# A change to a kernel

A Trainium2 kernel in raw Bass. Each change is traced through the code before it is run; then its result is given, and at the end why.

## The inputs

From the reference program:

~~~python
D_MODEL = 1024
BATCH = 1
SEQ = 256
DEPTH = 2
N_MEM = 256
D_FF = 2816
EPS = 1e-6
GLA_HEADS = 4
GLA_DK = D_MODEL // 2 // GLA_HEADS
GLA_DV = D_MODEL // GLA_HEADS
GLA_GATE_RANK = 16
GLA_GATE_TAU = 16.0
GLA_CHUNK = 64
MLA_HEADS = 8
MLA_Q_RANK = 384
MLA_KV_RANK = 256
MLA_NOPE = 128
MLA_ROPE = 64
MLA_DV = 128
ROPE_BASE = 10000.0
Q_BLOCK = 128
MEM_HEADS = 4
MEM_DH = 128
MEM_Q_WIDTH = MEM_HEADS * MEM_DH
MIX_WIDTH = D_MODEL + MEM_Q_WIDTH
GLA_WIDTHS = (GLA_HEADS * GLA_DK, GLA_HEADS * GLA_DK, GLA_HEADS * GLA_DV,
              GLA_GATE_RANK, GLA_HEADS * GLA_DV, MEM_Q_WIDTH)
GLA_IN = sum(GLA_WIDTHS)
GLA_SPLITS = tuple(int(c) for c in np.cumsum(GLA_WIDTHS)[:-1])
MLA_WIDTHS = (MLA_Q_RANK, MLA_KV_RANK, MLA_ROPE, MEM_Q_WIDTH)
MLA_IN = sum(MLA_WIDTHS)
MLA_SPLITS = tuple(int(c) for c in np.cumsum(MLA_WIDTHS)[:-1])
N_GLA = (DEPTH + 1) // 2
N_MLA = DEPTH // 2
DEPTH_2 = 1
D_MIX = D_MODEL
D_LRU = D_MIX // 2
LRU_HEADS = 8
CONV_WIDTH = 4
LRU_C = 8.0
def setup_inputs(seed=0):
    out = dict(first_inputs(seed))
    for name, value in second_inputs(seed + 1).items():
        if name != "x":
            out[name + "_2"] = value
    return out
def setup_inputs(seed=0):
    import zlib
    import numpy as np
    out = dict(_drawn_inputs(seed))
    spreads = {}
    factors = {'ffn1_norm': 3.083,
     'ffn2_norm': 3.936,
     'mem_norm': 7.709,
     'memq_norm': 8.0,
     'memk_norm': 8.0,
     'gla_out_norm': 4.093,
     'mla_q_norm': 8.0,
     'mla_kv_norm': 8.0,
     'mla_qn_norm': 8.0,
     'mla_qr_norm': 8.0,
     'mla_kn_norm': 8.0,
     'mla_kr_norm': 8.0,
     'norm1_g_2': 4.01,
     'conv_b_2': 3.542,
     'lru_ba_f_2': 29.041,
     'lru_bx_f_2': 27.014,
     'lru_ba_b_2': 33.028,
     'lru_bx_b_2': 21.443,
     'norm2_g_2': 4.974,
     'normf_g_2': 22.856}
    for name, (base, spread) in spreads.items():
        noise = np.random.default_rng([zlib.crc32(name.encode()), seed]).standard_normal(out[name].shape)
        drawn = base * np.exp(spread * noise) if base else spread * noise
        out[name] = __import__('jax').numpy.asarray(drawn.astype(out[name].dtype))
    for name, factor in factors.items():
        out[name] = (out[name] * factor).astype(out[name].dtype)
    return out
~~~

## The kernel

This version passes the check below. Parts that the changes do not touch are left out, as marked.

~~~python
from contextlib import ExitStack
import concourse.bass as bass
from concourse import mybir
import numpy as np
ALU = mybir.AluOpType
ACT = mybir.ActivationFunctionType
AX = mybir.AxisListType
F32 = mybir.dt.float32
F32R = mybir.dt.float32r
BF16 = mybir.dt.bfloat16
I32 = mybir.dt.int32
P = 128
D = 1024
KD = D // P
T = 256
TT = T // P
FF = 2816
EPS = 1e-6
HALF = 512
CW = 256
NCH = FF // CW
# ... lines 22 to 34 left out
NE, CAP, FE = 16, 32, 2048
NJ = P // CAP
SLOT = 2048
# ... lines 38 to 41 left out
def _pack(names):
    at = 0
    for name, n in names:
        VROW[name] = at
        at += n
    return at
# ... lines 48 to 89 left out
def program(nc, A, out):
    ctx = ExitStack()
    with ctx:
        def sem(name):
            return ctx.enter_context(nc.semaphore(name))
        def place(name, n):
            at = -(-nc.sbuf_base // 32) * 32
            return ctx.enter_context(nc.sbuf_tensor(name, [P, n], F32)), at
        ARENA = 18304
        bulk, bulk_at = place("bulk", 10 * SLOT + ARENA)
        keep, keep_at = place("keep", 52736 - 10 * SLOT - ARENA)
        wring = bulk[:, 0:10 * SLOT]
        arena = bulk[:, 10 * SLOT:]
        wall = bulk[:, 0:12 * SLOT]
        top = [0]
        def words(n):
            at = top[0]
            top[0] += n
            assert top[0] <= keep.shape[1]
            return keep[:, at:at + n]
        xT = words(KD * T).rearrange("p (k t) -> p k t", k=KD)
# ... lines 111 to 117 stand in the diff
        cst = words(NCONST)
        ident, ones = cst[:, C_ID:C_ID + P], cst[:, C_ONES:C_ONES + P]
        blk, rotm = cst[:, C_BLK:C_BLK + P], cst[:, C_ROT:C_ROT + P]
        causal, gmask = cst[:, C_CAUSAL:C_CAUSAL + P], cst[:, C_GMASK:C_GMASK + P].bitcast(I32)
        mean = cst[:, C_MEAN:C_MEAN + P]
        iota, pidx, epsc = cst[:, C_IOTA:C_IOTA + CAP], cst[:, C_PIDX:C_PIDX + 1], cst[:, C_EPS:C_EPS + 1]
        vec = words(NVA + NVB)
        lam8 = words(8)
        small = words(256)
        rrow = words(T)
# ... lines 128 to 145 stand in the diff
        def vcol(name, i=0):
            base = VROW[name] + (NVA if name in ("ba_f", "bx_f", "lam_f", "ba_b", "bx_b", "lam_b") else 0)
            return vec[:, base + i:base + i + 1]
        ps = ctx.enter_context(nc.psum_tensor("ps", [P, 8, HALF], F32))
        def bank(b):
            return ps[:, b, :]
        ybank = ps[:, 4:8, :].rearrange("p (t h) n -> p t h n", t=TT)
        def yT(k):
            return ps[:, 4 + k // 2, (k % 2) * T:(k % 2 + 1) * T]
# ... lines 155 to 173 left out
        gain2_loaded = sem("gain2_loaded")
        gu_ready = [sem("gu_ready0"), sem("gu_ready1")]
        dn_ready = [sem("dn_ready0"), sem("dn_ready1")]
        gu_used = sem("gu_used")
        dn_used = sem("dn_used")
        gu_hi = sem("gu_hi")
        dn_hi = sem("dn_hi")
# ... lines 181 to 186 stand in the diff
        hid_hi = sem("hid_hi")
        hid_ready = sem("hid_ready")
        y_done = sem("y_done")
        x_ready = sem("x_ready")
        mix_ready = [sem(f"mix_ready{i}") for i in range(MIX_SLOTS)]
        mix_hi = sem("mix_hi")
        mix_split = sem("mix_split")
# ... lines 194 to 206 left out
        sum_done = sem("sum_done")
# ... lines 208 to 279 left out
        def out_of(name):
            _, _, eng, n = where[name]
# ... lines 282 to 418 left out
        slot_no = {k: n for n, k in enumerate(mix_slots)}
# ... lines 420 to 462 left out
        for n, key in enumerate(mix_slots):
# ... lines 464 to 473 left out
            kind, i = hi_home[split_no[key]]
            return slot(i) if kind == "ring" else view(i, SLOT)
        def view(off, n):
            assert off + n <= ARENA
            return arena[:, off:off + n]
        def flat(ap):
# ... lines 480 to 486 stand in the diff
            return view((9232, 0)[1 - b if f == 3 else b] + i * SLOT, SLOT)
        catT = v3(0, CAT, T)
        catT_hi = v3(3072, CAT, T)
        memH = v3(15376, KD, T)
        mk = v3(3072, EH, T)
        mv = v3(4096, TT, MEMW)
        qm = v3(5120, EH, T)
        sqb = v3(6144, 2, HALF)
        rsb = v3(7168, 4, HALF)
        pT = v3(8192, 2, 2 * T)
        pp = memT.rearrange("p k t -> p (k t)").rearrange("p (b t m) -> p b t m", b=4, t=TT)
        q_T, k_T = v3(9216, GH, T), v3(10240, GH, T)
        bcum, gt1 = v3(11264, GH, T), v3(12288, GH, T)
        qe, ke, kdec, qi = v3(13312, GH, T), v3(14336, GH, T), v3(15360, GH, T), v3(16384, GH, T)
# ... lines 501 to 504 left out
        v_rows = ffnbuf.rearrange("p (t c) -> p t c", t=TT)
        r_rows = xn
        o_rows = xnT.rearrange("p k t -> p (k t)").rearrange("p (t c) -> p t c", t=TT)
# ... lines 508 to 512 left out
        cq, ckv, krt = v3(9216, 3, T), v3(9984, 2, T), view(10496, T)
        qn_T, qr_T = v3(10752, MH, T), v3(12800, MH // 2, T)
        kn_T = v3(13824, MH, T)
        rope_t = view(17424, 2 * T)
        tmp = v3(16384, 2, HALF)
        mv_rows = ffnbuf.rearrange("p (t c) -> p t c", t=TT)
        mixT = v3(0, KD, T)
        la_, lb_ = v3(2048, CT, T), v3(3072, CT, T)
        hf, hb = v3(4096, CT, T), v3(5120, CT, T)
        lr, li = v3(6160, CT, T), v3(7184, CT, T)
        ul = view(8208, CT * 260).rearrange("p (c t) -> p c t", c=CT)
        conv = v3(9248, CT, T)
        gel = v3(10272, CT, T)
        four = v3(11296, CT, T)
# ... lines 527 to 530 left out
        XT = v3(E0, KD, NE * CAP)
        SG = v3(E0 + 4096, TT, NE * CAP)
        S1 = v3(E0 + 5120, TT, NE * CAP)
        xn_hi = memhat.rearrange("p k t -> p (k t)").rearrange("p (t d) -> p t d", t=TT)
        xe = v3(E0 + 6144, KD, CAP)
        sge = v3(E0 + 6400, TT, P)
        pe_T = v3(E0 + 6656, TT, P)
# ... lines 538 to 540 left out
        eout = v3(E0 + 8448, 2, HALF)
        aff = v3(E0 + 9472, TT, NE)
# ... lines 543 to 547 left out
        slot_rows = v3(E0 + 10656, TT, NE)
# ... lines 549 to 552 left out
        def after(eng, used, f, c):
            if isinstance(c, int) and c < 2 and f != 2:
                if f:
                    eng.wait_ge(used, NCH * f)
            else:
                eng.wait_ge(used, NCH * f + c - 1)
# ... lines 559 to 568 left out
        def _(sp):
# ... lines 570 to 673 left out
            sp.wait_ge(dn_used, NFFN * NCH)
# ... lines 675 to 688 left out
        def y_waits(n):
            last = {1: (dn_used, NCH), 2: (wout_used, CAT // 2), 3: (dn_used, 2 * NCH), 4: (dn_used, 3 * NCH),
                    5: (wout_used, CAT), 6: (dn_used, 4 * NCH), 7: (wout_used, CAT + KD // 2)}[n]
# ... lines 692 to 716 left out
        piece_no = {p[0]: i for i, p in enumerate(pieces)}
# ... lines 718 to 731 left out
        def stat(at, h, i):
            return small[:, at + 8 * h + i:at + 8 * h + i + 2]
        def head_scale(causal_):
            return float(NOPE + ROPE) ** -0.5 if causal_ else float(EDH) ** -0.5
        def lru_bufs(dr):
            if dr == 0:
                return lr, li, la_, lb_
            return xnT[:, 0:CT, :], xnT[:, CT:KD, :], memhat[:, 0:CT, :], memhat[:, CT:KD, :]
        @block.tensor
        def _(pe):
# ... lines 742 to 746 left out
            def fed(n, b):
                pe.wait_ge(xnT_dve, 4 * n + b + 1)
            def mean_square(n, to):
                pe.wait_ge(sum_done, n + 1)
                return pe.matmul(to[:, 0:T], mean, sq[:, 0:T], start=True, stop=True)
            def zero_y():
                for b in range(4, 8):
                    pe.matmul(bank(b), zero_bf[0:1, 0:P], zero_bf[0:1, :], start=True, stop=False,
                              skip_group_check=True)
            def ffn(f):
                n, p = (0, 2, 3, 5)[f], PAR[f]
                q = 1 - p
                def terms(b, i, j, k):
# ... lines 760 to 806 stand in the diff
                    w_l, w_h = [hi(s).rearrange("p (j n) -> p j n", j=2) for s in (slot(3 * b + 2), w_hi(f, b, 2))]
                    for d in range(KD):
                        for j in range(2):
                            wl, wh = [w[:, j, d * P:(d + 1) * P] for w in (w_l, w_h)]
                            h_h, h_l = hi(hid)[:, b, j, :], hi(hid_lo)[:, b, j, :]
                            for m, (w_, h_) in enumerate(((wh, h_h), (wh, h_l), (wl, h_h))):
                                ins = pe.matmul(yT(d), w_, h_, start=(first and d % 2 == j == m == 0),
                                                stop=(last and j == 1 and m == 2), skip_group_check=True)
# ... lines 815 to 827 left out
                gate_up(NCH - 1, p)
                down(NCH - 2, q)
                down(NCH - 1, p, last=True)
# ... lines 831 to 848 left out
            def weights(key, k=KD):
                pe.wait_ge(mix_split, split_no[key] + 1)
                return [hi(s).rearrange("p (k n) -> p k n", k=k) for s in (mix_hi_part(key), mslot(key))]
            XNT, MEM = (hi(xnT), hi(xT_lo)), (hi(memH), hi(memT))
            def turned_split(name, w, c0, src):
                y = tbank(name)[:, 0:T]
                for k in range(KD):
                    w_h, w_l = w[0][:, k, c0:c0 + P], w[1][:, k, c0:c0 + P]
                    pe.matmul(y, w_h, src[0][:, k, :], start=(k == 0), stop=False)
                    pe.matmul(y, w_h, src[1][:, k, :], start=False, stop=False)
                    ins = pe.matmul(y, w_l, src[0][:, k, :], start=False, stop=(k == KD - 1))
                return ins
            def rows_split(name, w, src, t):
                y = tbank(name)[:, 0:CW]
                for k in range(KD):
                    x_h, x_l = [part[:, k, t * P:(t + 1) * P] for part in src]
                    pe.matmul(y, x_h, w[0][:, k, :], start=(k == 0), stop=False)
                    pe.matmul(y, x_h, w[1][:, k, :], start=False, stop=False)
# ... lines 867 to 881 left out
            def piece(name):
                _, sq, _, vals, m, _ = pieces[piece_no[name]]
# ... lines 884 to 890 left out
            def heads(kind, scores, values, between=None):
                tag, n, causal_, _, _, before = kind
                for i in range(n + 3):
# ... lines 894 to 909 left out
                    if i >= 3:
# ... lines 911 to 913 left out
                        for mt in range(TT):
                            q0 = P if causal_ and mt else 0
                            ins = pe.matmul(tbank(f"{tag}.pv{h}")[:, q0:T], values[:, mt, h * P:(h + 1) * P],
                                            pT[:, h % 2, mt * T + q0:(mt + 1) * T], start=(mt == 0), stop=(mt == 1),
                                            skip_group_check=True)
# ... lines 919 to 949 left out
            def project_out():
                for n, s in enumerate(WOUT2):
# ... lines 952 to 955 left out
                    for d in range(KD):
                        for j in range(2):
                            ins = pe.matmul(yT(d), w[:, j, d * P:(d + 1) * P], mixT[:, 2 * s + j, :],
                                            start=(n == 0 and d % 2 == j == 0), stop=(n == 3 and j == 1),
                                            skip_group_check=True)
# ... lines 961 to 1015 left out
            for t in range(TT):
                pe.wait_ge(*out_of(f"kd{t}"))
                pe.wait_ge(*out_of(f"v3{t}"))
# ... lines 1019 to 1144 left out
            for k in range(KD):
                if k % 2 == 0:
                    fed(6, k // 2)
                for i in range(CT):
                    w_h, w_l = [part[:, k, (i % 2) * P:(i % 2 + 1) * P] for part in wl[i // 2]]
# ... lines 1150 to 1176 left out
            for i in range(CT):
                begin(f"fb{i}")
                pe.wait_ge(*out_of(f"fa{i}1"))
                for cs in range(2):
                    for t in range(TT):
                        at = 2 * P + (2 * cs + t) * T
# ... lines 1183 to 1197 left out
            pe.wait_ge(sum_done, 8)
            for t in range(TT):
                ins = pe.matmul(tbank("R7")[:, t:t + 1], sq[:, t * P:(t + 1) * P], mean[:, 0:1], start=(t == 0), stop=True,
                                skip_group_check=True)
# ... lines 1202 to 1232 left out
            def expert(e):
# ... lines 1234 to 1262 left out
                for i in range(8, 12):
# ... lines 1264 to 1266 left out
                    for h in range(2):
                        for c in range(4):
                            ins = pe.matmul(ps[c * CAP:(c + 1) * CAP, 2 + h, :],
# ... lines 1270 to 1275 left out
                for t in range(TT):
                    for h in range(2):
                        ins = pe.matmul(ybank[:, t, h, :], pe_T[:, t, :], eout[:, h, :], start=False, stop=False,
                                        skip_group_check=True)
# ... lines 1280 to 1286 left out
        def _(act):
# ... lines 1288 to 1292 left out
            def feed(n, late=True):
                gname, g0 = GAINS[n]
                for b in range(4):
                    act.wait_ge(x_ready, 4 * n + b + 1)
                    if late:
                        for k in (2 * b, 2 * b + 1):
                            ins = act.activation(hi(xnT)[:, k, :], xT[:, k, :], ACT.Copy, scale=vcol(gname, g0 + k))
                        ins.then_inc(xnT_act, 1)
                    squares(b)
            def squares(b):
                act.activation(sq[:, b * 2 * T:(b + 1) * 2 * T], flat(xT[:, 2 * b:2 * b + 2, :]),
                               ACT.Square).then_inc(nsq_done, 1)
            def root(of):
                act.activation(rrow, of, ACT.Sqrt, bias=epsc).then_inc(r_root, 1)
            def feed_normed(n):
                gname, g0 = GAINS[n]
                for b in range(4):
                    act.wait_ge(xs_done, 4 * (1, 4).index(n) + b + 1)
                    for k in (2 * b, 2 * b + 1):
                        ins = act.activation(hi(xnT)[:, k, :], xs[:, k, :], ACT.Copy, scale=vcol(gname, g0 + k))
                    ins.then_inc(xnT_act, 1)
            def split_gu(f, c, b):
                gu_landed(act, f, c, b)
                after(act, gu_used, f, c)
                for i in range(2):
                    act.activation(hi(w_hi(f, b, i)), slot(3 * b + i), ACT.Copy).then_inc(gu_hi, 1)
            def split_dn(f, c, b):
                dn_landed(act, f, c, b)
                after(act, dn_used, f, c)
                act.activation(hi(w_hi(f, b, 2)), slot(3 * b + 2), ACT.Copy).then_inc(dn_hi, 1)
            def split_mix(key):
                n = split_no[key]
                mslot_landed(act, key)
                if key in (("memkv0", 2), ("memkv1", 2)):
                    act.wait_ge(dn_used, (NCH, 3 * NCH)[key[0] == "memkv1"] - 1)
                if hi_before[n] is not None:
                    mix_slot_free(act, hi_before[n])
                act.activation(hi(mix_hi_part(key)), mslot(key), ACT.Copy).then_inc(mix_hi, 1)
            def split_ahead(key):
                after_next = SPLIT_AFTER.get(key)
                if after_next is not None:
                    split_mix(after_next)
            def split_cat(L, first, last):
                for s in WOUT[L][first:last]:
                    act.activation(hi(catT_hi)[:, 2 * s:2 * s + 2, :], catT[:, 2 * s:2 * s + 2, :],
                                   ACT.Copy).then_inc(cat_hi, 1)
# ... lines 1339 to 1345 stand in the diff
                    for t in range(TT):
                        act.activation(memT[:, 4 * t:4 * t + 4, :], mem_rows[:, t, :], ACT.Square,
                                       accum_out=small[:, 18 + t:19 + t]).then_inc(mem_ssq, 1)
                    act.wait_ge(const_loaded, 16)
                act.wait_ge(rsum_done, f + 1)
                root(bank(4)[:, 0:T])
                if f == 0:
# ... lines 1353 to 1360 stand in the diff
                    if gu:
                        split_gu(f, c + 2, b)
                    if dn:
                        split_dn(f, c + 1, 1 - b)
                chunk(0, p)
                chunk(1, q)
# ... lines 1367 to 1369 left out
                chunk(NCH - 3, p)
                chunk(NCH - 2, q, gu=False)
                chunk(NCH - 1, p, gu=False, dn=False)
# ... lines 1373 to 1377 left out
            def evac(name, dst, src=None, func=ACT.Copy, **kw):
# ... lines 1379 to 1383 left out
            def mem_kv(L, n):
# ... lines 1385 to 1392 left out
                for s in range(2):
                    split_ahead((f"memkv{L}", 2 + s))
                    for t in range(TT):
                        evac(f"mv{L}.{s}{t}", mv[:, t, s * CW:(s + 1) * CW])
            def piece_squares(name):
                i = piece_no[name]
                _, sq, _, vals, _, _ = pieces[i]
                if i >= 2:
                    act.wait_ge(tile_done, done(pieces[i - 2][0]))
                n = vals[0][0].shape[-1]
                for j, (v, _) in enumerate(vals):
                    ins = act.activation(sq[:, j * n:(j + 1) * n], v, ACT.Square)
                ins.then_inc(sq_done, 1)
            def piece_log(name):
                i = piece_no[name]
                _, _, rs, vals, _, inv = pieces[i]
                n = vals[0][0].shape[-1]
# ... lines 1410 to 1412 left out
            def piece_root(name):
                _, _, rs, vals, _, _ = pieces[piece_no[name]]
                n = vals[0][0].shape[-1]
# ... lines 1416 to 1427 left out
            def heads(kind, between={}):
                tag, n, causal_, _, at, before = kind
                for i in range(n + 2):
                    if (i, 0) in between:
                        between[i, 0]()
                    if i < n:
                        act.wait_ge(mx_done, before + i + 1)
                        for t in range(TT):
                            m = (t + 1) * P if causal_ else T
                            ins = act.activation(pp[:, i % 4, t, 0:m], tbank(f"{tag}.sc{i}")[:, t * T:t * T + m], ACT.Exp,
                                                 bias=stat(at, i, 2)[:, t:t + 1], scale=head_scale(causal_),
# ... lines 1439 to 1442 left out
                    if i >= 2:
# ... lines 1444 to 1446 left out
                        if causal_:
                            act.activation(pT[:, h % 2, 0:T], bk[:, 0:T], ACT.Copy)
                            act.activation(pT[:, h % 2, 3 * P:4 * P], bk[:, 3 * P:4 * P], ACT.Copy).then_inc(act_out, 1)
                        else:
                            act.activation(pT[:, h % 2, :], bk, ACT.Copy).then_inc(act_out, 1)
# ... lines 1452 to 1460 left out
            act.activation(hi(w_hi(0, 0, 0)), slot(0), ACT.Copy).then_inc(gu_hi, 1)
            gu_landed(act, 0, 0, 0)
            act.activation(hi(w_hi(0, 0, 1)), slot(1), ACT.Copy).then_inc(gu_hi, 1)
# ... lines 1464 to 1470 left out
            act.activation(hi(alow_hi), alow_w, ACT.Copy).then_inc(alow_high, 1)
# ... lines 1472 to 1518 left out
            act.activation(r_rows, r_rows, ACT.Silu).then_inc(r_silu, 1)
# ... lines 1520 to 1651 left out
            for t in range(TT):
                act.wait_ge(*out_of(f"xr{2 * t + 1}"))
                act.activation(hi(xn_hi)[:, t, :], x[:, t, :], ACT.Copy, scale=rcol[:, t:t + 1]).then_inc(xn_high, 1)
# ... lines 1655 to 1657 left out
            def expert(e):
                act.wait_ge(moe_used, 12 * e + 4)
                act.activation(esilu, bank(0), ACT.Silu).then_inc(es_done, 1)
                act.wait_ge(tr_done, 2 * e + 1)
                act.activation(ehT, bank(0), ACT.Copy).then_inc(hT_ready, 1)
# ... lines 1663 to 1665 left out
                act.activation(eout[:, 0, :], bank(2), ACT.Copy).then_inc(eo_act, 1)
# ... lines 1667 to 1676 left out
        def _(dve):
# ... lines 1678 to 1682 left out
            def low(n, b, of):
                gname, g0 = GAINS[n]
                dve.wait_ge(xnT_act, 4 * n + b + 1)
                for k in (2 * b, 2 * b + 1):
                    ins = dve.scalar_tensor_tensor(out=hi(xT_lo)[:, k, :], in0=of[:, k, :], scalar=vcol(gname, g0 + k),
                                                   in1=as32(xnT)[:, k, :], op0=ALU.mult, op1=ALU.subtract)
                ins.then_inc(xnT_dve, 1)
            def take(n, b, factor):
                xs_, y_ = xT[:, 2 * b:2 * b + 2, :], ps[:, 4 + b, :].rearrange("p (k t) -> p k t", k=2)
# ... lines 1692 to 1694 left out
                else:
                    dve.wait_ge(*y_waits(n)[b])
                    dve.scalar_tensor_tensor(out=xs_, in0=y_, scalar=factor, in1=xs_, op0=ALU.mult,
                                             op1=ALU.add).then_inc(x_ready, 1)
# ... lines 1699 to 1704 left out
            def inverse(n):
                dve.wait_ge(r_root, n + 1)
                return dve.reciprocal(rrow, rrow)
            def normed(n):
                inverse(n).then_inc(dve_out, 1)
                dve.wait_ge(*out_of(f"R{n}"))
                for b in range(4):
                    dve.tensor_tensor(xs[:, 2 * b:2 * b + 2, :], xT[:, 2 * b:2 * b + 2, :],
                                      rrow.unsqueeze(1).broadcast_to([P, 2, T]), ALU.mult).then_inc(xs_done, 1)
                for b in range(4):
                    low(n, b, xs)
            def split_gu(f, c, b):
                for i in range(2):
                    dve.wait_ge(gu_hi, (c + NCH * f) * 2 + i + 1)
                    dve.tensor_tensor(hi(slot(3 * b + i)), slot(3 * b + i), as32(w_hi(f, b, i)), ALU.subtract).then_inc(gu_split, 1)
            def split_dn(f, c, b):
                dve.wait_ge(dn_hi, c + NCH * f + 1)
                dve.tensor_tensor(hi(slot(3 * b + 2)), slot(3 * b + 2), as32(w_hi(f, b, 2)), ALU.subtract).then_inc(dn_split, 1)
            def add_rows(factor, waits):
                for t in range(TT):
                    dve.wait_ge(*waits[t])
                    for h in range(2):
                        xs = x[:, t, h * HALF:(h + 1) * HALF]
                        ins = dve.scalar_tensor_tensor(out=xs, in0=ybank[:, t, h, :], scalar=factor, in1=xs,
                                                       op0=ALU.mult, op1=ALU.add)
                    ins.then_inc(x_ready, 1)
            def split_mix(key):
                dve.wait_ge(mix_hi, split_no[key] + 1)
                dve.tensor_tensor(hi(mslot(key)), mslot(key), as32(mix_hi_part(key)), ALU.subtract).then_inc(mix_split, 1)
# ... lines 1734 to 1737 left out
            def split_cat(L, first, last):
                for n in range(first, last):
# ... lines 1740 to 1742 left out
                    dve.tensor_tensor(hi(catT)[:, 2 * s:2 * s + 2, :], c, as32(catT_hi)[:, 2 * s:2 * s + 2, :],
                                      ALU.subtract).then_inc(cat_split, 1)
            def lambdas():
                dve.wait_ge(lam_exp, 1)
                y, s_, s2, pl = small[:, 20:28], small[:, 200:208], small[:, 208:216], small[:, 216:224]
                link(dve.tensor_scalar(s_, y, 2.0, None, ALU.add))
# ... lines 1749 to 1751 left out
                link(dve.tensor_scalar(pl, s2, 1.0 / 17, 1.0 / 15, ALU.mult, ALU.add))
                for n in (13, 11, 9, 7, 5, 3, 1):
                    link(dve.tensor_tensor(pl, pl, s2, ALU.mult))
                    link(dve.tensor_scalar(pl, pl, 1.0 / n, None, ALU.add))
                link(dve.tensor_tensor(pl, pl, s_, ALU.mult))
                link(dve.tensor_scalar(pl, pl, -2.0, None, ALU.mult))
                link(dve.scalar_tensor_tensor(out=pl, in0=vec[:, NVA + 16:NVA + 24], scalar=0.0, in1=pl, op0=ALU.min,
                                              op1=ALU.add))
                dve.tensor_scalar(lam8, pl, LRU_C, None, ALU.mult).then_inc(lam_done, 1)
# ... lines 1761 to 1783 stand in the diff
                        split_gu(f, c + 2, b)
                    if dn:
                        split_dn(f, c + 1, 1 - b)
                chunk(0, p)
                chunk(1, q)
                if f == 3:
# ... lines 1790 to 1793 left out
                chunk(NCH - 3, p)
                chunk(NCH - 2, q, gu=False)
                chunk(NCH - 1, p, gu=False, dn=False)
# ... lines 1797 to 1814 left out
            def mem_kv(L, n):
# ... lines 1816 to 1821 left out
                for s in range(2):
                    split_ahead((f"memkv{L}", 2 + s))
                    for t in range(TT):
                        evac(f"mv{L}.{s}{t}", mv[:, t, s * CW:(s + 1) * CW])
            def norm_pieces(names):
                for name in names:
                    i = piece_no[name]
                    _, _, rs, vals, _, _ = pieces[i]
                    dve.wait_ge(rs_done, i + 1)
                    for v, gain in vals:
                        ins = dve.scalar_tensor_tensor(out=v, in0=v, scalar=gain, in1=rs[:, 0:v.shape[-1]],
                                                       op0=ALU.mult, op1=ALU.mult)
                    ins.then_inc(nrm_done, 1)
            def heads(kind, between={}):
                tag, n, causal_, cat0, at, before = kind
                for i in range(n + 3):
                    if i < n:
                        bk = tbank(f"{tag}.sc{i}")
                        dve.wait_ge(tile_done, done(f"{tag}.sc{i}"))
                        if causal_:
                            diag = bk.rearrange("p (a c) -> p a c", c=P)[:, 0:4:3, :]
                            link(dve.tensor_tensor(diag, diag, causal.unsqueeze(1).broadcast_to([P, 2, P]), ALU.add))
                            dve.tensor_reduce(stat(at, i, 0)[:, 0:1], bk[:, 0:P], AX.X, ALU.max, negate=True)
                            link(dve.tensor_reduce(stat(at, i, 0)[:, 1:2], bk[:, T:2 * T], AX.X, ALU.max, negate=True))
                        else:
                            link(dve.tensor_reduce(stat(at, i, 0), bk.rearrange("p (a c) -> p a c", c=T), AX.X, ALU.max,
                                                   negate=True))
                        dve.tensor_scalar(stat(at, i, 2), stat(at, i, 0), head_scale(causal_), None,
# ... lines 1850 to 1852 left out
                    if 1 <= i <= n:
                        h = i - 1
                        dve.wait_ge(*out_of(f"{tag}.sc{h}"))
                        link(dve.reciprocal(stat(at, h, 6), stat(at, h, 4)))
                        for t in range(TT):
                            m = (t + 1) * P if causal_ else T
                            pr = pp[:, h % 4, t, 0:m]
                            ins = dve.tensor_scalar(pr, pr, stat(at, h, 6)[:, t:t + 1], None, ALU.mult)
# ... lines 1861 to 1875 left out
            dve.tensor_tensor(hi(alow_w), alow_w, as32(alow_hi), ALU.subtract).then_inc(alow_split, 1)
# ... lines 1877 to 1884 left out
            for h in range(GH):
                name = f"la{h}"
                if where[name][2] == "dve":
                    dve.wait_ge(tile_done, done(name))
                    dve.tensor_scalar(gt1[:, h, :], tbank(name)[:, 0:T], vcol("gla_b", h), None,
                                      ALU.add).then_inc(dve_out, 1)
# ... lines 1891 to 1897 left out
            dve.tensor_tensor(f1.rearrange("p (c s) -> p c s", s=GC), cv,
                              cv[:, :, GC // 2 - 1:GC // 2].broadcast_to([P, GH * T // GC, GC]),
                              ALU.subtract).then_inc(g_diff, 2)
            dve.tensor_tensor(flat(kdec).rearrange("p (c s) -> p c s", s=GC),
                              cv[:, :, GC - 1:GC].broadcast_to([P, GH * T // GC, GC]), cv,
                              ALU.subtract).then_inc(g_diff, 1)
# ... lines 1904 to 1936 left out
            def states(n):
                for hp in range(2):
                    name = f"u{n}{hp}"
                    dve.wait_ge(tile_done, done(name))
                    if n == 0:
                        dve.wait_ge(dn_used, NCH)
# ... lines 1943 to 1993 left out
            def squares(name):
                i = piece_no[name]
                _, sq_, _, vals, _, _ = pieces[i]
# ... lines 1997 to 2017 left out
            def turn_k():
# ... lines 2019 to 2023 left out
                dve.tensor_tensor(krt, krt, tmp[:, 0, 0:T], ALU.add).then_inc(rope_done, 1)
            def turn_q(p):
# ... lines 2026 to 2029 left out
                dve.tensor_tensor(tp, tbank(f"rq{p}").rearrange("p (h t) -> p h t", h=2),
                                  sin.unsqueeze(1).broadcast_to([P, 2, T]), ALU.mult).then_inc(dve_out, 1)
                link(dve.tensor_tensor(q2, q2, cos.unsqueeze(1).broadcast_to([P, 2, T]), ALU.mult))
                dve.wait_ge(*out_of(f"rq{p}"))
                dve.tensor_tensor(q2, q2, tp, ALU.add).then_inc(rope_done, 1)
# ... lines 2035 to 2080 left out
            def scaled(name, dst):
                dve.wait_ge(tile_done, done(name))
                dve.tensor_tensor(dst, tbank(name)[:, 0:T], rrow, ALU.mult).then_inc(dve_out, 1)
            split_ahead(("win2", 0))
            dve.wait_ge(*out_of("R6"))
            dve.reciprocal(rrow, rrow).then_inc(r_done, 1)
# ... lines 2087 to 2150 left out
            w_, src = work[0:NE, :], affT[0:NE, :]
# ... lines 2152 to 2158 left out
            dve.tensor_tensor(cums[0:NE, :], cums[0:NE, :], w_, ALU.mult).then_inc(r_slot, 1)
# ... lines 2160 to 2178 left out
            def expert(e):
                dve.wait_ge(moe_used, 12 * e + 8)
                dve.wait_ge(es_done, e + 1)
                dve.tensor_tensor(ehid, esilu, bank(1), ALU.mult).then_inc(eh_done, 1)
# ... lines 2183 to 2185 left out
                dve.tensor_copy(flat(pe_T), bank(1)[:, 0:TT * P]).then_inc(peT_ready, 1)
                dve.wait_ge(moe_used, 12 * e + 12)
                dve.tensor_copy(eout[:, 1, :], bank(3)).then_inc(eo_dve, 1)
# ... lines 2189 to 2200 left out
        def _(pool):
# ... lines 2202 to 2207 left out
            def split_mix(key):
                pool.wait_ge(mix_hi, split_no[key] + 1)
                pool.wait_ge(mix_split, split_no[key])
                pool.tensor_tensor(hi(mslot(key)), mslot(key), as32(mix_hi_part(key)), ALU.subtract).then_inc(mix_split, 1)
            def norm_sum(n):
# ... lines 2213 to 2215 left out
                pool.tensor_tensor(sq[:, 0:T], sq[:, 0:T], sq[:, T:2 * T], ALU.add).then_inc(sum_done, 1)
            def mem_gain(L):
# ... lines 2218 to 2221 left out
                pool.tensor_tensor(hi(memT), memT, as32(memH), ALU.subtract).then_inc(memT_done, 1)
# ... lines 2223 to 2237 left out
            pool.tensor_tensor(rv, rv, gout.unsqueeze(1).broadcast_to([P, TT * GH, GDV]), ALU.mult).then_inc(rg_done, 1)
# ... lines 2239 to 2268 left out
            for t in range(TT):
# ... lines 2270 to 2272 left out
                pool.tensor_tensor(hi(xn)[:, t, :], xn[:, t, :], as32(xn_hi)[:, t, :], ALU.subtract).then_inc(xn_low, 1)
            def tokens(e):
                pool.tensor_copy(xe, XT[:, :, bass.ds(e * CAP, CAP)]).then_inc(xe_ready, 1)
# ... lines 2276 to 2327 left out
~~~

## The check

Each version is built for the chip and then run in the instruction-level simulator with its race detector on. The run must end, and the outputs must be finite and agree with the reference within bounds. A version can fail by a data race, a semaphore race, a deadlock, NaN or inf, wrong values, a read of memory that it has not written, or a refusal by the build. The simulator fills memory that was never written with NaN and refuses most reads of bytes that still belong to an earlier tile.

## Change 1, to the kernel above

~~~diff
--- before.py
+++ after.py
@@ -111,7 +111,7 @@
         xn = words(TT * D).rearrange("p (t d) -> p t d", t=TT)
         xnT = words(KD * T).rearrange("p (k t) -> p k t", k=KD)
         ffnbuf = words(4 * 2 * CW)
-        gate_sb = ffnbuf[:, 0:4 * CW].rearrange("p (b j t) -> p b j t", b=2, j=2)
+        gu_sb = ffnbuf[:, 0:4 * CW].rearrange("p (j i t) -> p j i t", j=2, i=2)
         hid = ffnbuf[:, 4 * CW:8 * CW].rearrange("p (b j t) -> p b j t", b=2, j=2)
         memhat = words(KD * T).rearrange("p (k t) -> p k t", k=KD)
         memT = words(KD * T).rearrange("p (k t) -> p k t", k=KD)
@@ -128,18 +128,25 @@
         x = xnT.rearrange("p k t -> p (k t)").rearrange("p (t d) -> p t d", t=TT)
         sq = xn.rearrange("p t d -> p (t d)")
         xs = sq.rearrange("p (k t) -> p k t", k=KD)
-        up_sb = sq[:, 2 * T:4 * T].rearrange("p (j t) -> p j t", j=2)
+        lo_sb = sq[:, 2 * T:4 * T].rearrange("p (i t) -> p i t", i=2)
         rcol = small[:, 28:30]
+        ARENA_X = 6160
+        X_LO, X_HI = bulk.shape[1] - ARENA + ARENA_X, (keep_at - bulk_at) // 4 + 2 * KD * T
+        x_parts = nc.alloc_sbuf_tensor_at("x_parts", [P, X_HI + KD * T - X_LO], F32R, offset=bulk_at + 4 * X_LO)
         rounded = {}
         def hi(ap):
             n = 1
             for d in ap.shape[1:]:
                 n *= d
             at = (bulk_at if ap.tensor.name == bulk.name else keep_at) + 4 * ap.offset
+            if n == KD * T and (at - bulk_at) // 4 in (X_LO, X_HI):
+                return bass.AP(x_parts, (at - bulk_at) // 4 - X_LO, [[x_parts.shape[1], P]] + [list(d) for d in ap.ap[1:]])
             key = (at, n)
             if key not in rounded:
                 rounded[key] = nc.alloc_sbuf_tensor_at(f"part{at}", [P, n], F32R, offset=at)
             return bass.AP(rounded[key], 0, [[n, P]] + [list(d) for d in ap.ap[1:]])
+        def x_both(k):
+            return bass.AP(x_parts, k * T, [[x_parts.shape[1], P], [X_HI - X_LO, 2], [1, T]])
         def as32(ap):
             return hi(ap).bitcast(F32)
         zero_bf = ctx.enter_context(nc.sbuf_tensor("zero_bf", [1, HALF], BF16))
@@ -181,6 +188,8 @@
         gu_split = sem("gu_split")
         dn_split = sem("dn_split")
         ga_done = sem("ga_done")
+        gu_first = sem("gu_first")
+        gu_second = sem("gu_second")
         gu_free = sem("gu_free")
         gate_done = sem("gate_done")
         hid_full = sem("hid_full")
@@ -480,7 +489,7 @@
             return ap.rearrange("p a b -> p (a b)")
         def v3(off, a, b):
             return view(off, a * b).rearrange("p (a b) -> p a b", a=a)
-        xT_lo = v3(6160, KD, T)
+        xT_lo = v3(ARENA_X, KD, T)
         hid_lo = view(8208, 4 * CW).rearrange("p (b j t) -> p b j t", b=2, j=2)
         PAR = (0, 0, 1, 1)
         def w_hi(f, b, i):
@@ -760,47 +769,52 @@
                     w_l, w_h = [hi(s).rearrange("p (k n) -> p k n", k=KD) for s in (slot(3 * b + i), w_hi(f, b, i))]
                     w_l, w_h = [w[:, k, j * P:(j + 1) * P] for w in (w_l, w_h)]
                     return (w_h, hi(xnT)[:, k, :]), (w_h, hi(xT_lo)[:, k, :]), (w_l, hi(xnT)[:, k, :])
+                def gu_step(b, i, j, k):
+                    (w_h, _), _, (w_l, x_h) = terms(b, i, j, k)
+                    pe.matmul(bank(2 * j + i), w_h, x_both(k), start=(k == 0), stop=False,
+                              skip_group_check=True)
+                    return pe.matmul(ps[:, 2 * j + i, 0:T], w_l, x_h, start=False, stop=(k == KD - 1),
+                                     skip_group_check=True)
                 def gate_up_first(b):
                     if f:
                         pe.wait_ge(gu_split, NCH * f * 2 + 2)
-                    for k in range(KD if f else 0):
-                        if k % 2 == 0:
-                            fed(n, k // 2)
-                        for j in range(2):
+                    if f:
+                        for j, k in [(j, k) for k in range(KD - 3) for j in range(2)] + [(j, k) for j in range(2)
+                                                                                           for k in range(KD - 3, KD)]:
+                            if j == 0 and k % 2 == 0:
+                                fed(n, k // 2)
                             for i in range(2):
-                                y = ps[:, 2 * b + j, i * T:(i + 1) * T]
-                                for m, (w_, x_) in enumerate(terms(b, i, j, k)):
-                                    ins = pe.matmul(y, w_, x_, start=(k == i == m == 0), stop=(k == KD - 1 and m == 2),
-                                                    skip_group_check=True)
+                                ins = gu_step(b, i, j, k)
+                            if j == 0 and k == KD - 1:
+                                ins.then_inc(gu_first, 1)
                     for m in range(0 if f else 3):
                         for i in range(2):
                             pe.wait_ge((gu_hi, gu_hi, gu_split)[m], i + 1)
-                            for k in range(KD):
-                                if i == 0 and k % 2 == 0:
+                            for j, k in ([(j, k) for k in range(KD) for j in range(2)] if m < 2 else
+                                         [(j, k) for j in range(2) for k in range(KD)]):
+                                if i == j == 0 and k % 2 == 0:
                                     if m == 0:
                                         pe.wait_ge(xnT_act, k // 2 + 1)
                                     if m == 1:
                                         fed(n, k // 2)
-                                for j in range(2):
-                                    w_, x_ = terms(b, i, j, k)[m]
-                                    ins = pe.matmul(ps[:, 2 * b + j, i * T:(i + 1) * T], w_, x_, start=(k == i == m == 0),
-                                                    stop=(k == KD - 1 and m == 2), skip_group_check=True)
+                                w_, x_ = terms(b, i, j, k)[m]
+                                ins = pe.matmul(ps[:, 2 * j + i, 0:T], w_, x_, start=(k == m == 0),
+                                                stop=(k == KD - 1 and m == 2), skip_group_check=True)
+                                if i == 1 and j == 0 and k == KD - 1 and m == 2:
+                                    ins.then_inc(gu_first, 1)
                     ins.then_inc(gu_used, 1)
                     if f == 0:
                         pe.wait_ge(const_loaded, 16)
                     mean_square(n, bank(4)).then_inc(rsum_done, 1)
                 def gate_up(c, b):
-                    if not (isinstance(c, int) and c < 2):
-                        pe.wait_ge(gu_free, NCH * f + c - 1)
                     for j in range(2):
+                        pe.wait_ge(gu_free, (c + NCH * f) * 2 + j - 1)
                         for i in range(2):
                             if j == 0:
                                 pe.wait_ge(gu_split, (c + NCH * f) * 2 + i + 1)
-                            y = ps[:, 2 * b + j, i * T:(i + 1) * T]
                             for k in range(KD):
-                                for m, (w_, x_) in enumerate(terms(b, i, j, k)):
-                                    ins = pe.matmul(y, w_, x_, start=(k == m == 0), stop=(k == KD - 1 and m == 2))
-                    ins.then_inc(gu_used, 1)
+                                ins = gu_step(b, i, j, k)
+                        ins.then_inc((gu_first, gu_used)[j], 1)
                 def down(c, b, first=False, last=False):
                     pe.wait_ge(dn_split, c + NCH * f + 1)
                     pe.wait_ge(hid_ready, c + NCH * f + 1)
@@ -1339,7 +1353,15 @@
             def ffn(f):
                 p = PAR[f]
                 q = 1 - p
+                def second_part(c, j):
+                    act.wait_ge((gu_first, gu_used)[j], c + NCH * f + 1)
+                    act.wait_ge(gu_free, (c + NCH * f) * 2 + j)
+                    act.activation(lo_sb, ps[:, 2 * j:2 * j + 2, T:2 * T], ACT.Copy).then_inc(gu_second, 1)
                 split_gu(f, 1, q)
+                if f:
+                    act.wait_ge(sum_done, (1, 3, 4, 6)[f])
+                    second_part(0, 0)
+                    second_part(0, 1)
                 split_dn(f, 0, p)
                 if f == 0:
                     act.wait_ge(mem_loaded, 16)
@@ -1353,8 +1375,11 @@
                     act.wait_ge(mem_ssq, 2)
                     act.activation(small[:, 18:20], small[:, 18:20], ACT.Sqrt, bias=epsc, scale=1.0 / D).then_inc(mem_ssq, 1)
                 def chunk(c, b, gu=True, dn=True):
-                    act.wait_ge(ga_done, c + NCH * f + 1)
-                    act.activation(gate_sb[:, b], gate_sb[:, b], ACT.Silu).then_inc(gate_done, 1)
+                    if not (isinstance(c, int) and c == 0):
+                        second_part(c, 0)
+                        second_part(c, 1)
+                    act.wait_ge(ga_done, (c + NCH * f) * 2 + 2)
+                    act.activation(gu_sb[:, :, 0, :], gu_sb[:, :, 0, :], ACT.Silu).then_inc(gate_done, 1)
                     if isinstance(c, int) and f == c == 0:
                         for b_ in range(4):
                             evac(f"mh{b_}", memhat[:, 2 * b_:2 * b_ + 2, :], tbank(f"mh{b_}"))
@@ -1761,23 +1786,40 @@
             def ffn(f):
                 n, p = (0, 2, 3, 5)[f], PAR[f]
                 q = 1 - p
+                def gu_sum(c, j):
+                    if isinstance(c, int) and f == c == 0:
+                        dve.wait_ge((gu_first, gu_used)[j], 1)
+                        ins = dve.tensor_copy(gu_sb[:, j], ps[:, 2 * j:2 * j + 2, 0:T])
+                    else:
+                        dve.wait_ge(gu_second, (c + NCH * f) * 2 + j - 1)
+                        if j == 0:
+                            dve.wait_ge(hid_ready, c + NCH * f)
+                        ins = dve.tensor_tensor(gu_sb[:, j], ps[:, 2 * j:2 * j + 2, 0:T], lo_sb, ALU.add)
+                    ins.then_inc(gu_free, 1)
+                def gu_scaled(c, j):
+                    r2 = rrow.unsqueeze(1).broadcast_to([P, 2, T])
+                    dve.wait_ge(gu_free, (c + NCH * f) * 2 + j + 1)
+                    dve.tensor_tensor(gu_sb[:, j], gu_sb[:, j], r2, ALU.mult).then_inc(ga_done, 1)
                 split_gu(f, 1, q)
+                gu_sum(0, 0)
+                gu_sum(0, 1)
                 split_dn(f, 0, p)
                 inverse(n).then_inc(r_done, 1)
                 dve.wait_ge(r_done, f + 1)
                 def chunk(c, b, gu=True, dn=True):
-                    r2 = rrow.unsqueeze(1).broadcast_to([P, 2, T])
-                    dve.wait_ge(gu_used, c + NCH * f + 1)
-                    dve.tensor_tensor(gate_sb[:, b], ps[:, 2 * b:2 * b + 2, 0:T], r2, ALU.mult).then_inc(ga_done, 1)
-                    dve.tensor_tensor(up_sb, ps[:, 2 * b:2 * b + 2, T:2 * T], r2, ALU.mult).then_inc(gu_free, 1)
-                    dve.wait_ge(gu_free, c + NCH * f + 1)
+                    for j in range(2):
+                        if not (isinstance(c, int) and c == 0):
+                            gu_sum(c, j)
+                        gu_scaled(c, j)
+                    gate, up = gu_sb[:, :, 0, :], gu_sb[:, :, 1, :]
+                    dve.wait_ge(ga_done, (c + NCH * f) * 2 + 2)
                     dve.wait_ge(gate_done, c + NCH * f + 1)
-                    dve.tensor_tensor(gate_sb[:, b], gate_sb[:, b], up_sb, ALU.mult).then_inc(hid_full, 1)
+                    dve.tensor_tensor(gate, gate, up, ALU.mult).then_inc(hid_full, 1)
                     after(dve, dn_used, f, c)
                     dve.wait_ge(hid_full, c + NCH * f + 1)
-                    dve.tensor_copy(hi(hid)[:, b], gate_sb[:, b]).then_inc(hid_hi, 1)
+                    dve.tensor_copy(hi(hid)[:, b], gate).then_inc(hid_hi, 1)
                     dve.wait_ge(hid_hi, c + NCH * f + 1)
-                    dve.tensor_tensor(hi(hid_lo)[:, b], gate_sb[:, b], as32(hid)[:, b], ALU.subtract).then_inc(hid_ready, 1)
+                    dve.tensor_tensor(hi(hid_lo)[:, b], gate, as32(hid)[:, b], ALU.subtract).then_inc(hid_ready, 1)
                     if isinstance(c, int) and f == c == 0:
                         mem_rows_normed()
                     if gu:
~~~

### Trace

1. Hunks in order.
- `gate_sb` becomes `gu_sb`, layout (j, i, t), 1024 words of `ffnbuf`, no longer double-buffered by b.
- `up_sb` becomes `lo_sb` = `sq[:, 512:1024]`, one buffer of shape [2, 256]. New float32r alias `x_parts` spans `xT_lo` to `xnT`; `hi` routes both through it; `x_both(k)` is a [P, 2, T] operand.
- New semaphores `gu_first`, `gu_second`.
- `xT_lo` offset named `ARENA_X` (6160, unchanged).
- PE: `gu_step` writes `bank(2*j+i)`; `gate_up_first` reordered; `gate_up` waits on `gu_free` per j.
- ACT: `second_part` copies columns 256:512 of banks 2j, 2j+1 into `lo_sb`; Silu waits `ga_done` ≥ 2(c+11f)+2.
- DVE: `gu_sum`, `gu_scaled`, and a rewritten chunk tail.

2. Addresses of `x_parts`. `bulk` holds 20480+18304 = 38784 words = 155136 bytes, a multiple of 32, so `keep` can follow directly and (keep_at − bulk_at)//4 = 38784. X_LO = 38784 − 18304 + 6160 = 26640. `xT` takes 2048 words and `xn` 2048, so `xnT` begins at keep word 4096: X_HI = 42880, matching `hi(xnT)`. The step X_HI − X_LO = 16240 is below the 32768 at which the Trainium skill, SBUF — State Buffer, reports a code-generation failure. Width is 42880+2048−26640 = 18288; the last element for k=7 is 1792+16240+255 = 18287, inside. No new space is taken, as the tensor is placed at an explicit offset.

3. `gu_step` arithmetic. The first matmul streams 2×256 = 512 columns into one whole bank: columns 0:256 get w_h·x_lo, columns 256:512 get w_h·x_hi. The second adds w_l·x_hi into 0:256 with `start=False`. At k=0 the first has `start=True` and writes every column, so each bank holds one group and all later matmuls accumulate. The sum of both halves is the three old terms. Legal: 512 fp32 columns, one bank. For f=0, c=0 all three terms go to columns 0:T with `start=(k == m == 0)` once per bank, and DVE only copies 0:T, which is right.

4. Semaphore counts, with g = c + 11f. `gu_first` and `gu_used` each rise once per chunk: after chunk g both reach g+1. `gu_free` rises once per `gu_sum`: 2g+j+1 after `gu_sum(c, j)`. `ga_done` likewise 2g+j+1 after `gu_scaled`. `gu_second` is skipped for g=0 (`if f:` and `c == 0` guards), then rises twice per chunk: after `second_part(c, j)` it is 2(g−1)+j+1 = 2g+j−1. Check: g=1, j=0 gives 1; g=1, j=1 gives 2; g=11, j=0 gives 21; g=43, j=1 gives 86. DVE waits `gu_second` ≥ 2g+j−1: equal in each case. The −1 that looks like an off-by-one is the skipped first chunk.

5. PE overwrite of banks 2j, 2j+1. `pe.wait_ge(gu_free, 2g + j - 1)`: the previous chunk's `gu_sum(g−1, j)` leaves 2(g−1)+j+1 = 2g+j−1. For g=1: j=0 waits 1, j=1 waits 2. That sum itself waited on ACT's copy of the same banks, so both readers are finished. In `gate_up_first` for f>0 no wait was added or removed; ordering against earlier users of banks 0 to 3 rests on `fed` and on lines left out. The old code used only banks 2b, 2b+1 for chunk 0, so two banks are new at that point; `fed(n, 0)` follows `x_ready`, which follows the mixer's final projection.

6. Bank collisions. The Trainium skill, PSUM — Partial Sum Buffer, warns that two engines on one bank collide even as readers. ACT reads banks 2j, 2j+1 after `gu_first`/`gu_used` ≥ g+1, attached to the last matmul of that j; matmuls complete in program order. In `gate_up_first` with f>0 the list ends j=0: k=5,6,7 then j=1: k=5,6,7, so banks 0,1 are complete at `gu_first` and only banks 2,3 are written later. With f=0, m=2, i=0 finishes banks 0 and 2, then i=1, j=0 finishes bank 1 and increments; bank 3 follows. Except in chunk 0 of f = 0, where DVE alone reads them, DVE reads the same banks only after `gu_second`, so ACT and DVE take turns.

7. Single buffer `lo_sb`. Write by `second_part(c, j)` waits `gu_free` ≥ 2g+j, the value left by the immediately preceding `gu_sum`, the last reader of `lo_sb` (except at g=1, j=0, where that sum is a plain `tensor_copy` and does not read it). g=1, j=0 waits 2; g=1, j=1 waits 3 = `gu_sum(1,0)`. Closed. The region aliases `sq`: for f>0 ACT waits `sum_done` ≥ (3,4,6) = n+1, the same value `mean_square` uses, so the pool has read `sq[:, T:4T]`; `mean_square` reads only `sq[:, 0:T]`. `normed` uses `xs` for n in (1,4), not the ffn norms. For f=0 the first write is in chunk 1, after ACT's `rsum_done` wait, which follows `sum_done` ≥ 1.

8. Single buffer `gu_sb`. Is `gu_sum(c, j)` ordered after the previous chunk's readers? `dve.wait_ge(hid_ready, g)` at j=0 covers the final subtract of chunk g−1; that chain passes through `hid_hi`, `hid_full`, `ga_done` and `gate_done`, hence the read of `up` and ACT's Silu. j=1 issues after the same wait. `gu_scaled` waits 2g+j+1 on its own sum; Silu waits 2g+2, both scalings; the product waits `ga_done` and `gate_done`. `rrow` is ready through `r_done` before any chunk. The new early writes `gu_sum(0, ·)` into `ffnbuf` alias `v_rows`/`mv_rows`, whose readers are matmuls ahead of the `gu_first` matmul on PE. Each DVE op has at most one PSUM input.

9. Deadlock, f>0 opening. ACT: `split_gu(f,1)`, `sum_done`, `second_part(0,0)`, then `second_part(0,1)` needs `gu_free` ≥ 22f+1 from DVE's `gu_sum(0,0)`, which follows DVE's `split_gu(f,1)`, fed by ACT's earlier `gu_hi`. DVE `gu_sum(0,1)` needs `gu_second`, given. `rsum_done` comes from PE right after `gate_up_first`. No cycle. For f=0 `gu_split` 1,2 come from DVE code ahead of `ffn`, as before.

10. Deadlock, steady state. PE order is `gate_up(c+1)` then `down(c)`. `gate_up(c+1)` j needs `gu_sum(c, j)`, which needs `gate_up(c)` and `hid_ready` of chunk c−1, whose `after(dve, dn_used, …)` needs `down(c−3)`, long issued. `gu_split` for c+1 comes at the end of DVE chunk c−1, from ACT chunk c−1 with `gu_used` ≥ g. ACT's `split_dn(c+1)` waits `dn_used` ≥ g, i.e. `down(c−1)`, behind `gate_up(c)`, which needs nothing from chunk c. For f=0, c=0 the `mh` tiles, PE lines 815 to 827 and `tbank` are left out; their banks cannot be read from the printed lines.

11. Weighing. Counts agree on every new wait, both single buffers are closed, and each bank has one group and one engine at a time. Residual doubt lies in unprinted `tbank` choices near chunk 0 and in the wide alias `x_parts`. The riskiest new access is ACT's write of `lo_sb`, closed by `act.wait_ge(gu_free, (c + NCH * f) * 2 + j)` and the `sum_done` wait. The forecast is a pass.

Verdict before the run: it passes the check (chance of passing: 72 in 100).

### Result

The version passed the check. It also gave the right result on a Trainium2 chip.

## Why change 1 passed

A near version read memory that it had not written, or went out of bounds:

~~~text
RuntimeError: Attempt to read data for sbuf tensor everything_49 (id: 8) accessed memory that's potentially conflicting with
  - part188032_542 (line 141, 
~~~

From that version to this one (the hunks that bear on the fault; 2 others are left out):

~~~diff
--- before.py
+++ after.py
@@ -131,4 +131,7 @@
         lo_sb = sq[:, 2 * T:4 * T].rearrange("p (i t) -> p i t", i=2)
         rcol = small[:, 28:30]
+        ARENA_X = 6160
+        X_LO, X_HI = bulk.shape[1] - ARENA + ARENA_X, (keep_at - bulk_at) // 4 + 2 * KD * T
+        x_parts = nc.alloc_sbuf_tensor_at("x_parts", [P, X_HI + KD * T - X_LO], F32R, offset=bulk_at + 4 * X_LO)
         rounded = {}
         def hi(ap):
@@ -137,12 +140,12 @@
                 n *= d
             at = (bulk_at if ap.tensor.name == bulk.name else keep_at) + 4 * ap.offset
+            if n == KD * T and (at - bulk_at) // 4 in (X_LO, X_HI):
+                return bass.AP(x_parts, (at - bulk_at) // 4 - X_LO, [[x_parts.shape[1], P]] + [list(d) for d in ap.ap[1:]])
             key = (at, n)
             if key not in rounded:
                 rounded[key] = nc.alloc_sbuf_tensor_at(f"part{at}", [P, n], F32R, offset=at)
             return bass.AP(rounded[key], 0, [[n, P]] + [list(d) for d in ap.ap[1:]])
-        everything = nc.alloc_sbuf_tensor_at("everything", [P, bulk.shape[1] + keep.shape[1]], F32R, offset=bulk_at)
-        def both(a, b):
-            at = [ap.offset + ((keep_at - bulk_at) // 4 if ap.tensor.name == keep.name else 0) for ap in (a, b)]
-            return bass.AP(everything, at[0], [[everything.shape[1], P], [at[1] - at[0], 2]] + [list(d) for d in a.ap[1:]])
+        def x_both(k):
+            return bass.AP(x_parts, k * T, [[x_parts.shape[1], P], [X_HI - X_LO, 2], [1, T]])
         def as32(ap):
             return hi(ap).bitcast(F32)
@@ -769,5 +772,5 @@
                 def gu_step(b, i, j, k):
                     (w_h, _), _, (w_l, x_h) = terms(b, i, j, k)
-                    pe.matmul(bank(2 * j + i), w_h, both(xnT[:, k, :], xT_lo[:, k, :]), start=(k == 0), stop=False,
+                    pe.matmul(bank(2 * j + i), w_h, x_both(k), start=(k == 0), stop=False,
                               skip_group_check=True)
                     return pe.matmul(ps[:, 2 * j + i, 0:T], w_l, x_h, start=False, stop=(k == KD - 1),
~~~

The most fragile place is the two-part moving operand of `gu_step`, which reads `xT_lo` and `xnT` in one access pattern and so needs a tensor spanning both. The rule comes from the simulator's message: most reads are refused when their bytes belong to another tensor.

The near version read through `everything`, while `hi()` wrote those bytes through its own `part{at}` aliases. The message names that pair: `everything_49` against `part188032_542`. That part is likely the alias of `xnT`, the first half that `both(xnT[:, k, :], xT_lo[:, k, :])` reads: X_HI = 42880 words = 171520 bytes, which puts `bulk_at` at 16512, a multiple of 32.

This version keeps one name. `if n == KD * T and (at - bulk_at) // 4 in (X_LO, X_HI): return bass.AP(x_parts, ...)` sends the ACT writes of `hi(xnT)` and the DVE writes of `hi(xT_lo)` through `x_parts`, and `x_both(k)` reads `x_parts`. Before the change, writer and reader shared the cached `part` alias from `rounded`, which protected them.

The arithmetic holds too: `x_both` puts x_lo in columns 0:256 and x_hi in 256:512, and the halves are summed later. The near version on the chip is not run. The bytes would be the same there, so its refusal is likely the simulator's only.

The trace in hindsight. Step 5 is false in two details, though its conclusion stands. For g = 1 the sum waited for is `gu_sum(0, 0)` or `gu_sum(0, 1)` of f = 0, a plain `tensor_copy` with no ACT copy before it, so DVE is the only reader there. And `fed(n, 0)` follows the mixer's final projection only for f = 1 and f = 3: for f = 2 (n = 3), `y_waits` names `(dn_used, 2 * NCH)`, the previous ffn. Steps 1 and 2 hold the deciding fact: `hi` routes both parts through `x_parts`, with X_LO = 26640, X_HI = 42880 and step 16240, all recounted. The trace never tested the rule that writer and reader must use the same tensor name; step 11 left "the wide alias `x_parts`" as a doubt and ranked `lo_sb` as riskier. Step 2 assumed that `keep` follows `bulk` directly. Steps 5, 8 and 10 rested on left-out lines (users of banks 0 to 3, readers of `v_rows`/`mv_rows`, `tbank` and the `mh` tiles). The pass with the race detector settles those doubts and the alias for the simulator; the chip run gave the right result.

To carry over. When a change adds an alias tensor at a fixed offset so that one operand spans two buffers, check that the last writer of the bytes it reads goes through that same tensor; the simulator refuses most reads under a name other than the one that last wrote the bytes.
